# A change to a kernel

A Trainium2 kernel in Tile for eight cores. Each change is traced through the code before it is run; then its result is given, and at the end why.

## The inputs

From the reference program:

~~~python
D_MODEL = 1024
BATCH = 1
SEQ = 2048
DEPTH = 1
CHUNK = 64
D_MIX = 2 * D_MODEL
D_MLSTM = D_MIX // 2
D_CONV = D_MIX - D_MLSTM
N_HEADS = 4
HEAD_DIM = D_MLSTM // N_HEADS
CONV_WIDTH = 31
D_IN_PROJ = 5 * D_MLSTM + 2 * N_HEADS + 3 * D_CONV
EPS = 1e-6
M_INIT = -1e30
kernel_name = "hybrid_mlstm_conformer_conv_block"
_first_inputs = setup_float32
_narrow_inputs = setup_float32
_drawn_inputs = setup_float32
def setup_float32(seed: int = 0) -> dict:
    key = jax.random.key(0)
    ks = jax.random.split(key, 12)
    f32 = jnp.float32
    x = jax.random.normal(ks[0], (BATCH, SEQ, D_MODEL), f32)
    norm_g = 1.0 + 0.02 * jax.random.normal(ks[1], (DEPTH, D_MODEL), f32)
    w_in = jax.random.normal(ks[2], (DEPTH, D_MODEL, D_IN_PROJ), f32) * D_MODEL ** -0.5
    i_bias = 0.1 * jax.random.normal(ks[3], (DEPTH, N_HEADS), f32)
    f_bias = (jnp.linspace(3.0, 6.0, N_HEADS, dtype=f32)[None, :]
              + 0.1 * jax.random.normal(ks[4], (DEPTH, N_HEADS), f32))
    b_gates = jnp.concatenate([i_bias, f_bias], axis=-1)
    mh_norm_g = 1.0 + 0.02 * jax.random.normal(ks[5], (DEPTH, D_MLSTM), f32)
    conv_w = jax.random.normal(ks[6], (DEPTH, CONV_WIDTH, D_CONV), f32) * CONV_WIDTH ** -0.5
    conv_b = 0.02 * jax.random.normal(ks[7], (DEPTH, D_CONV), f32)
    conv_ln_g = 1.0 + 0.02 * jax.random.normal(ks[8], (DEPTH, D_CONV), f32)
    conv_ln_b = 0.02 * jax.random.normal(ks[9], (DEPTH, D_CONV), f32)
    w_out = jax.random.normal(ks[10], (DEPTH, D_MIX, D_MODEL), f32) * D_MIX ** -0.5
    final_norm_g = 1.0 + 0.02 * jax.random.normal(ks[11], (D_MODEL,), f32)
    return {"x": x, "norm_g": norm_g, "w_in": w_in, "b_gates": b_gates,
            "mh_norm_g": mh_norm_g, "conv_w": conv_w, "conv_b": conv_b,
            "conv_ln_g": conv_ln_g, "conv_ln_b": conv_ln_b, "w_out": w_out,
            "final_norm_g": final_norm_g}
def setup_float32(seed=0):
    import zlib
    import numpy as np
    out = dict(_first_inputs(seed))
    spreads = {}
    factors = {'norm_g': 2.764,
     'mh_norm_g': 7.209,
     'conv_b': 6.48,
     'conv_ln_g': 8.0,
     'conv_ln_b': 8.0,
     'final_norm_g': 2.828}
    for name, (base, spread) in spreads.items():
        noise = np.random.default_rng([zlib.crc32(name.encode()), seed]).standard_normal(out[name].shape)
        drawn = base * np.exp(spread * noise) if base else spread * noise
        out[name] = __import__('jax').numpy.asarray(drawn.astype(out[name].dtype))
    for name, factor in factors.items():
        out[name] = (out[name] * factor).astype(out[name].dtype)
    return out
def setup_float32(seed=0):
    out = dict(_narrow_inputs(seed))
    wider = {'mh_norm_g': 3.92, 'conv_ln_g': 5.44, 'conv_ln_b': 5.17, 'final_norm_g': 3.18}
    for name, times in wider.items():
        mean = out[name].mean()
        out[name] = (mean + times * (out[name] - mean)).astype(out[name].dtype)
    return out
def setup_float32(seed=0):
    import zlib
    import numpy as np
    out = dict(_drawn_inputs(seed))
    spreads = {}
    factors = {}
    for name, (base, spread) in spreads.items():
        noise = np.random.default_rng([zlib.crc32(name.encode()), seed]).standard_normal(out[name].shape)
        drawn = base * np.exp(spread * noise) if base else spread * noise
        out[name] = __import__('jax').numpy.asarray(drawn.astype(out[name].dtype))
    for name, factor in factors.items():
        out[name] = (out[name] * factor).astype(out[name].dtype)
    return out
def setup_inputs():
    return {k: jnp.asarray(v).astype(jnp.bfloat16) for k, v in setup_float32(0).items()}
~~~

## The kernel

This version passes the check below.

~~~python
import numpy as np
import ml_dtypes
import concourse.bass as bass
import concourse.tile as tile
from concourse import mybir
F32 = mybir.dt.float32
BF = mybir.dt.bfloat16
ACT = mybir.ActivationFunctionType
ALU = mybir.AluOpType
AX = mybir.AxisListType
GROUPS = [list(range(8))]
EPS = 1e-6
HC = ("core_a", "core_b")
def input_shard_spec():
    return {
        "conv_w": (None, None, HC),
        "conv_b": (None, HC),
        "conv_ln_g": (None, HC),
        "conv_ln_b": (None, HC),
        "mh_norm_g": (None, HC),
    }
def _const_tables():
    s = np.arange(128)
    idn = np.eye(128, dtype=np.float32)
    tri = (s[:, None] <= s[None, :]).astype(np.float32)
    neg = np.where(s[:, None] <= s[None, :], 0.0, -1e30).astype(np.float32)
    anti = np.zeros((128, 32), np.float32)
    for l in range(31):
        anti[30 - l, l] = 1.0
    mk = np.zeros((128, 16), np.float32)
    mk[s, s // 8] = 0.5
    f = np.concatenate([idn, tri, neg], 1)
    b = np.concatenate([idn, anti, mk], 1).astype(ml_dtypes.bfloat16)
    return f, b
def kernel(tc, ins, outs):
    nc = tc.nc
    pid = nc.partition_id()
    head = pid // 2
    half = pid % 2
    out = outs[0]
    x = ins["x"][0]
    win = ins["w_in"][0].rearrange("(k p) n -> p k n", p=128)
    wout_d = ins["w_out"][0].rearrange("(k p) n -> p k n", p=128)
    from contextlib import ExitStack
    with ExitStack() as es:
        P = es.enter_context(tc.tile_pool(name="main", bufs=1))
        XP = es.enter_context(tc.tile_pool(name="xp", bufs=2))
        WK = es.enter_context(tc.tile_pool(name="wk", bufs=2))
        SM = es.enter_context(tc.tile_pool(name="sm", bufs=1))
        PS = es.enter_context(tc.tile_pool(name="ps", bufs=8, space=bass.MemoryType.PSUM))
        DR = es.enter_context(tc.tile_pool(name="dr", bufs=1, space=bass.MemoryType.DRAM))
        def ps(shape, dt=F32):
            t = PS.tile([128, 512] if dt == F32 else [128, 1024], dt, tag="ps", name="ps")
            if len(shape) == 2:
                return t[:shape[0], :shape[1]]
            n = shape[1] * shape[2]
            return t[:shape[0], :n].rearrange("p (a b) -> p a b", b=shape[2])
        es.enter_context(tc.manual_schedule(engines={mybir.EngineType.PE, mybir.EngineType.DVE, mybir.EngineType.Activation, mybir.EngineType.Pool}))
        tf, tb = _const_tables()
        t_f = nc.inline_tensor(tf, name="ctabf")
        t_b = nc.inline_tensor(tb, name="ctabb")
        t_half = nc.inline_tensor(np.array([[0.0] * 128, [1.0] * 128], np.float32), name="chalf")
        def allgather(o, i, pat):
            with tc.collective(replica_groups=GROUPS, shared_outs=[o], sems=1) as cc:
                inc = cc.remote_dma_broadcast_einops(o, i, remote_sem=cc.sems[0], repeat=pat)
                cc.wait_inc(cc.sems[0], inc, acquire=[o])
        def alltoall(o, pairs, pat="R p S t -> S p R t"):
            with tc.collective(replica_groups=GROUPS, shared_outs=[o], sems=1) as cc:
                inc = 0
                for oo, ii in pairs:
                    inc += cc.remote_dma_broadcast_einops(oo, ii, remote_sem=cc.sems[0], rearrange=pat)
                cc.wait_inc(cc.sems[0], inc, acquire=[o])
        def rsqrt(o, i, n, p=128):
            nc.gpsimd.tensor_tensor(out=o, in0=i, in1=mhalf[:p, :n], op=ALU.pow)
        warm = P.tile([128, 512], BF, name="warm", tag="t_ct")
        nc.vector.memset(warm[:], 0.0)
        def warmup(n):
            pz = ps([128, 512])
            for i in range(n):
                nc.tensor.matmul(pz, warm[:, 0:128], warm[:], start=i == 0, stop=i == n - 1)
        warmup(12)
        onesf = P.tile([128, 128], F32, name="onesf")
        nc.vector.memset(onesf[:], 1.0)
        mhalf = SM.tile([128, 16], F32, name="mhalf")
        nc.vector.memset(mhalf[:], -0.5)
        va = P.tile([128, 8, 257], BF, name="va")
        nc.vector.memset(va[:, :, 256:257], 1.0)
        Z = SM.tile([128, 2, 48], BF, name="Z")
        nc.vector.memset(Z[:], 0.0)
        Pex = SM.tile([128, 9], F32, name="Pex")
        nc.vector.memset(Pex[:, 0:1], 0.0)
        cwn = SM.tile([31, 256], BF, name="cwn")
        nc.scalar.dma_start(cwn[:], ins["conv_w"][0])
        cB = P.tile([128, 176], BF, name="cB")
        nc.scalar.dma_start(cB[:], t_b[:, :])
        idb, anti, mk = cB[:, 0:128], cB[:, 128:160], cB[:, 160:176]
        gb = P.tile([128, 1024], BF, name="gb", tag="t_gb")
        nc.scalar.dma_start(gb[:], ins["norm_g"][0:1, :].partition_broadcast(128))
        xall = P.tile([128, 8, 1024], BF, name="xall", tag="xog")
        def xload(c):
            nc.sync.dma_start(xall[:, c, :], x[bass.ds(half * 1024 + c * 128, 128), :])
        wv = P.tile([128, 8, 261], BF, name="wv", tag="t_wv")
        nc.gpsimd.dma_start(wv[:, :, 256:261], win[:, :, bass.ds(head + 5120, 5)])
        xload(0)
        xload(1)
        xload(2)
        nc.sync.dma_start(wv[:, :, 0:256], win[:, :, bass.ds(head * 256 + 2048, 256)])
        xload(3)
        for c in range(4, 8):
            xload(c)
        xh = P.tile([32, 1024], BF, name="xh")
        nc.sync.dma_start(xh[:], x[bass.ds(half * 992, 32), :])
        hf = SM.tile([128, 1], F32, name="hf")
        nc.gpsimd.dma_start(hf[:], t_half[bass.ds(half, 1), :].rearrange("o p -> p o"))
        bgn = SM.tile([128, 2], BF, name="bgn")
        bgsrc = ins["b_gates"][0:1, :]
        nc.gpsimd.dma_start(bgn[:, 0:1], bgsrc[:, bass.ds(head, 1)].partition_broadcast(128))
        nc.gpsimd.dma_start(bgn[:, 1:2], bgsrc[:, bass.ds(head + 4, 1)].partition_broadcast(128))
        wall = P.tile([128, 4, 8, 256], BF, name="wall", tag="wog")
        def wload(i, off):
            w = wall[:, i] if i < 4 else P.tile([128, 8, 256], BF, name="w5", tag="t_w5")
            nc.sync.dma_start(w[:, :, :], win[:, :, bass.ds(head * 256 + off, 256)])
            return w
        pw = ps([128, 2, 32], BF)
        for m in range(2):
            nc.tensor.transpose(pw[:, m, 0:31], cwn[:, m * 128:(m + 1) * 128], anti[0:31, 0:31])
        uT = P.tile([128, 8, 1056], BF, name="uT")
        rs = SM.tile([128, 9, 2], F32, name="rs")
        G = SM.tile([128, 8, 2], F32, name="G")
        xs = [(xall[:, c, :], 128, 32 + 128 * c) for c in range(8)] + [(xh[:], 32, 0)]
        xns = {}
        def xg(i):
            xt, n, _ = xs[i]
            xns[i] = XP.tile([128, 1024], BF, name="xn", tag="xn", bufs=3)
            nc.vector.tensor_tensor(xns[i][:n, :], xt[:n, :], gb[:n, :], ALU.mult)
        def sq(i):
            xt, n, _ = xs[i]
            junk = XP.tile([128, 1024], BF, name="junk", tag="junk")
            nc.scalar.activation(junk[:n, :], xt[:n, :], ACT.Square, scale=1.0 / 32, accum_out=rs[:n, i, 0:1])
        def eps(i):
            n = xs[i][1]
            nc.vector.tensor_scalar(rs[:n, i, 0:1], rs[:n, i, 0:1], EPS, None, ALU.add)
            rsqrt(rs[:n, i, 1:2], rs[:n, i, 0:1], 1, n)
        def xn_(i):
            n = xs[i][1]
            nc.vector.tensor_scalar(xns[i][:n, :], xns[i][:n, :], rs[:n, i, 1:2], None, ALU.mult)
        def xT(i):
            _, n, col = xs[i]
            pa, pb = ps([128, 5, n], BF), ps([128, 3, n], BF)
            for k in range(8):
                nc.tensor.transpose(pa[:, k, :] if k < 5 else pb[:, k - 5, :], xns[i][:n, k * 128:(k + 1) * 128], idb[:n, :n])
            nc.vector.tensor_copy(uT[:, 0:5, col:col + n], pa)
            nc.scalar.copy(uT[:, 5:8, col:col + n], pb)
        def vproj(c):
            pv = ps([128, 261])
            for k in range(8):
                nc.tensor.matmul(pv, uT[:, k, 32 + 128 * c:160 + 128 * c], wv[:, k, :], start=k == 0, stop=k == 7)
            nc.scalar.copy(va[:, c, 0:256], pv[:, 0:256])
            nc.scalar.copy(G[:, c, :], pv[:, 256:261:4])
        warmup(4)
        xg(0)
        sq(0)
        xg(1)
        sq(1)
        eps(0)
        nc.vector.tensor_copy(Z[:, :, 8:39], pw[:, :, 0:31])
        xn_(0)
        eps(1)
        zdr = DR.tile([256, 48], BF, name="zdr")
        nc.scalar.dma_start(zdr[:].rearrange("(m p) k -> p m k", p=128), Z[:])
        wpad = P.tile([128, 16, 40], BF, name="wpad", tag="t_D")
        zv = zdr[:].rearrange("(g c) k -> c g k", c=16)
        for p_ in range(8):
            nc.sync.dma_start(wpad[p_::8, :, :], zv[:, :, 8 - p_:48 - p_])
        for c in range(9):
            if c:
                xn_(c)
            if c + 2 < 9:
                sq(c + 2)
                xg(c + 2)
            xT(c)
            if c < 2:
                warmup(3 - c)
            if c + 2 < 9:
                eps(c + 2)
            if c:
                vproj(c - 1)
        wg = wload(0, 6152)
        wa = wload(1, 5128)
        cF = P.tile([128, 384], F32, name="cF")
        nc.sync.dma_start(cF[:], t_f[:, :])
        idf, tri, neg = cF[:, 0:128], cF[:, 128:256], cF[:, 256:384]
        wk = wload(2, 1024)
        Wb = P.tile([128, 16, 40, 16], BF, name="Wb", tag="t_wb")
        for g in range(16):
            nc.gpsimd.tensor_tensor(
                out=Wb[:, g, :, :],
                in0=wpad[:, g, :].unsqueeze(2).to_broadcast([128, 40, 16]),
                in1=mk.unsqueeze(1).to_broadcast([128, 40, 16]), op=ALU.mult)
        def projT(w, m, n0, nn):
            p = ps([128, nn])
            for k in range(8):
                nc.tensor.matmul(p, w[:, k, m * 128:(m + 1) * 128], uT[:, k, n0:n0 + nn], start=k == 0, stop=k == 7)
            return p
        nc.vector.tensor_tensor(G[:], G[:], bgn[:].unsqueeze(1).to_broadcast([128, 8, 2]), ALU.add)
        Gi, Gf = G[:, :, 0], G[:, :, 1]
        e1 = SM.tile([128, 8], F32, name="e1")
        nc.scalar.activation(e1[:], Gf, ACT.Abs)
        nc.scalar.activation(e1[:], e1[:], ACT.Exp, scale=-1.0)
        nc.scalar.activation(e1[:], e1[:], ACT.Ln, bias=1.0)
        lf = SM.tile([128, 8], F32, name="lf")
        nc.vector.scalar_tensor_tensor(lf[:], Gf, 0.0, e1[:], ALU.min, ALU.subtract)
        nc.vector.tensor_tensor_scan(Pex[:, 1:9], onesf[:, 0:8], lf[:], 0.0, ALU.mult, ALU.add)
        ct = P.tile([128, 2, 8, 132], BF, name="ct", tag="t_ct")
        cg = P.tile([128, 16, 132], BF, name="cg", tag="t_cg")
        def glu(m, n):
            pg = projT(wg, m, 352 * n, 352)
            th = WK.tile([128, 512], BF, name="th", tag="th", bufs=3)
            nc.scalar.activation(th[:, 0:352], pg, ACT.Tanh, scale=0.5)
            pa = projT(wa, m, 352 * n, 352)
            nc.vector.scalar_tensor_tensor(
                ct[:, m, :, 44 * n:44 * n + 44].rearrange("c p j -> c j p"),
                th[:, 0:352].rearrange("c (j p) -> c j p", p=8), 1.0,
                pa.rearrange("c (j p) -> c j p", p=8), ALU.add, ALU.mult)
            if n == 0:
                nc.vector.tensor_scalar(ct[:, m, :, 0:4], ct[:, m, :, 0:4], hf[:], None, ALU.mult)
            if n == 2:
                for g in range(8 * m, 8 * m + 8):
                    nc.sync.dma_start(cg[:, g, :], ct[16 * (g % 8):16 * (g % 8) + 16, g // 8, :, :])
        glu(0, 0)
        pF = ps([128, 9])
        nc.tensor.matmul(pF, onesf[:], Pex[:], start=True, stop=False)
        nc.tensor.matmul(pF[:, 0:8], tri, lf[:], start=False, stop=True)
        Fs = SM.tile([128, 9], F32, name="Fs")
        nc.vector.tensor_copy(Fs[:], pF)
        ap_ = SM.tile([128, 8], F32, name="ap_")
        nc.vector.tensor_tensor(ap_[:], Gi, Fs[:, 0:8], ALU.subtract)
        glu(0, 1)
        pA = ps([8, 128])
        nc.tensor.transpose(pA, ap_[:], idf)
        aT = SM.tile([8, 128], F32, name="aT")
        nc.vector.tensor_copy(aT[:], pA)
        adr = DR.tile([8, 128], F32, name="adr")
        glu(0, 2)
        nc.scalar.dma_start(adr[:], aT[:])
        wq = wload(3, 0)
        wzc = wload(4, 7176)
        glu(1, 0)
        glu(1, 1)
        ar = P.tile([128, 1024], F32, name="ar", tag="t_ar")
        nc.scalar.dma_start(ar[:], adr[:].rearrange("(o c) t -> o (c t)", o=1).partition_broadcast(128))
        glu(1, 2)
        hm1 = SM.tile([128, 1], F32, name="hm1")
        nc.vector.tensor_scalar(hm1[:], hf[:], -1.0, 1e30, ALU.add, ALU.mult)
        cb = SM.tile([128, 256], BF, name="cb")
        nc.sync.dma_start(cb[:], ins["conv_b"][0:1, :].partition_broadcast(128))
        woz = P.tile([128, 8, 512], BF, name="woz")
        nc.sync.dma_start(woz[:, :, 0:256], win[:, :, bass.ds(head * 256 + 3072, 256)])
        nc.sync.dma_start(woz[:, :, 256:512], win[:, :, bass.ds(head * 256 + 4096, 256)])
        prm = SM.tile([128, 3, 2], BF, name="prm")
        for i, k in enumerate(("conv_ln_g", "conv_ln_b", "mh_norm_g")):
            nc.sync.dma_start(prm[:, i, :], ins[k][0].rearrange("(k p) -> p k", p=128))
        wo = P.tile([128, 16, 1024], BF, name="wout")
        for i in (2, 3, 0, 1):
            nc.sync.dma_start(wo[:, 4 * i:4 * i + 4, :], wout_d[:, 4 * i:4 * i + 4, :])
        fgb = P.tile([128, 1024], BF, name="fgb", tag="t_gb")
        nc.sync.dma_start(fgb[:], ins["final_norm_g"].rearrange("(o d) -> o d", o=1).partition_broadcast(128))
        kT = P.tile([128, 2, 1024], BF, name="kT")
        kn = P.tile([128, 8, 256], BF, name="kn", tag="t_kn")
        kw1 = P.tile([128, 8, 256], BF, name="kw1", tag="t_kw")
        cm = P.tile([128, 1024], F32, name="cm", tag="t_cm")
        nml = SM.tile([128, 1], F32, name="nml")
        w1 = SM.tile([128, 8], F32, name="w1")
        for n in range(2):
            for m in range(2):
                p = projT(wk, m, 32 + 512 * n, 512)
                if m == 0:
                    nc.scalar.activation(kT[:, m, 512 * n:512 * n + 512], p, ACT.Copy, scale=1.0 / 16)
                else:
                    nc.vector.tensor_scalar(kT[:, m, 512 * n:512 * n + 512], p, 1.0 / 16, None, ALU.mult)
            if n == 0:
                nc.vector.tensor_tensor_scan(cm[:], ar[:], ar[:], -1e30, ALU.max, ALU.max)
                nc.vector.tensor_scalar(nml[:], cm[:, 1023:1024], -1.0, None, ALU.mult)
                nc.scalar.activation(w1[:], ap_[:], ACT.Exp, bias=nml[:])
        lng2 = SM.tile([128, 2, 2], F32, name="lng2")
        nc.vector.tensor_scalar(lng2[:], prm[:, 0:2, :], 0.5, None, ALU.mult)
        lng4 = SM.tile([128, 2, 2], F32, name="lng4")
        nc.vector.tensor_scalar(lng4[:], prm[:, 0:2, :], 0.25, None, ALU.mult)
        mhg = SM.tile([128, 2], F32, name="mhg")
        nc.vector.tensor_scalar(mhg[:], prm[:, 2, :], 0.5, None, ALU.mult)
        def kt(c):
            pk = ps([128, 2, 128], BF)
            for d in range(2):
                nc.tensor.transpose(pk[:, d, :], kT[:, d, c * 128:(c + 1) * 128], idb)
            nc.scalar.copy(kn[:, c, :], pk)
            nc.vector.tensor_scalar(kw1[:, c, :], kn[:, c, :], w1[:, c:c + 1], None, ALU.mult)
        y = P.tile([128, 8, 256], BF, name="y", tag="t_y")
        for b in range(4):
            p = ps([128, 512])
            for gi in range(4):
                g = 4 * b + gi
                for s in range(5):
                    nc.tensor.matmul(
                        p[:, gi * 128:(gi + 1) * 128], cg[:, g, 4 - s:132 - s],
                        Wb[:, g, 8 * s:8 * s + 8, :].rearrange("p q c -> p (q c)"),
                        start=s == 0, stop=s == 4)
            for gi in range(4):
                g = 4 * b + gi
                nc.vector.tensor_tensor(
                    y[:, :, 16 * g:16 * g + 16],
                    p[:, gi * 128:(gi + 1) * 128].rearrange("j (q c) -> j q c", q=8),
                    cb[:, 16 * g:16 * g + 16].unsqueeze(1).to_broadcast([128, 8, 16]), ALU.add)
            kt(2 * b)
            kt(2 * b + 1)
        st = SM.tile([128, 8, 2], F32, name="st")
        bss = SM.tile([128, 8, 6], F32, name="bss")
        for q in range(8):
            nc.vector.bn_stats(bss[:, q, :], y[:, q, :])
        for q in range(8):
            nc.vector.bn_aggr(st[:, q, :], bss[:, q, :])
        sta = SM.tile([128, 4, 2, 16], F32, name="sta")
        allgather(sta[:].rearrange("p h a f -> p (h a) f"), st[:].rearrange("p q f -> p (q f)"), "R p f -> S p R f")
        qT = P.tile([128, 2, 1024], BF, name="qT")
        def qproj(m, n):
            p = projT(wq, m, 32 + 512 * n, 512)
            nc.scalar.copy(qT[:, m, 512 * n:512 * n + 512], p)
        qproj(0, 0)
        Cx = P.tile([128, 516], BF, name="Cx")
        for d in range(2):
            pC = ps([128, 257])
            for c in range(8):
                nc.tensor.matmul(pC, kw1[:, c, d * 128:(d + 1) * 128], va[:, c, :], start=c == 0, stop=c == 7)
            nc.vector.tensor_copy(Cx[:, d * 257:(d + 1) * 257], pC)
        nc.vector.tensor_tensor(Cx[:, 514:516].bitcast(F32), cm[:, 1023:1024], Fs[:, 8:9], ALU.add)
        Cr8 = P.tile([128, 8, 516], BF, name="Cr8", tag="xog")
        allgather(Cr8[:], Cx[:], "R p f -> S p R f")
        Cr = P.tile([128, 516], BF, name="Cr")
        nc.sync.dma_start(Cr[:].unsqueeze(1), Cr8[:, bass.ds(head * 2, 1), :])
        qproj(1, 0)
        qproj(0, 1)
        qproj(1, 1)
        sel = SM.tile([128, 4, 16], F32, name="sel")
        nc.vector.tensor_tensor(sel[:], sta[:, :, 1, :], sta[:, :, 0, :], ALU.subtract)
        nc.vector.scalar_tensor_tensor(sel[:], sel[:], hf[:], sta[:, :, 0, :], ALU.mult, ALU.add)
        sv = sel[:].rearrange("p h (q f) -> p f q h", f=2)
        mv = SM.tile([128, 2, 8], F32, name="mv")
        nc.vector.tensor_reduce(mv[:, 0, :], sv[:, 0], AX.X, ALU.add)
        nc.vector.tensor_scalar(mv[:, 0, :], mv[:, 0, :], 0.25, None, ALU.mult)
        dm = SM.tile([128, 8, 4], F32, name="dm")
        nc.vector.tensor_tensor(dm[:], sv[:, 0], mv[:, 0, :].unsqueeze(2).to_broadcast([128, 8, 4]), ALU.subtract)
        nc.vector.tensor_tensor(dm[:], dm[:], dm[:], ALU.mult)
        nc.vector.tensor_tensor(dm[:], dm[:], sv[:, 1], ALU.add)
        nc.vector.tensor_reduce(mv[:, 1, :], dm[:], AX.X, ALU.add)
        nc.vector.tensor_scalar(mv[:, 1, :], mv[:, 1, :], 0.25, EPS, ALU.mult, ALU.add)
        lr = SM.tile([128, 8], F32, name="lr")
        rsqrt(lr[:], mv[:, 1, :], 8)
        late = P.tile([128, 4, 2, 1024], BF, name="late", tag="wog")
        szc = late[:, 0]
        yn = late[:, 1].rearrange("p a (b c) -> p (a b) c", c=256)
        cT = late[:, 2]
        rc = late[:, 3].rearrange("p m (P R t) -> p m P R t", P=2, R=8)
        cTs = cT.rearrange("p m (P S t) -> p m P S t", P=2, S=8)
        def zcproj(m, n):
            p = projT(wzc, m, 32 + 512 * n, 512)
            th = WK.tile([128, 512], BF, name="th", tag="th", bufs=3)
            nc.scalar.activation(th[:], p, ACT.Tanh, scale=0.5)
            nc.vector.scalar_tensor_tensor(szc[:, m, 512 * n:512 * n + 512], th[:], 1.0, p, ALU.add, ALU.mult)
        def silu_m(m):
            pq = ps([128, 8, 128], BF)
            for q in range(8):
                nc.tensor.transpose(pq[:, q, :], yn[:, q, m * 128:(m + 1) * 128], idb)
            pt = pq.rearrange("p q j -> p j q")
            tv = WK.tile([128, 1024], BF, name="tv", bufs=1)
            th2 = WK.tile([128, 1024], BF, name="th2", bufs=1)
            nc.scalar.activation(th2[:].rearrange("p (j q) -> p j q", q=8), pt, ACT.Tanh, scale=lng2[:, 0, m:m + 1], bias=lng2[:, 1, m:m + 1])
            nc.vector.tensor_scalar(tv[:].rearrange("p (j q) -> p j q", q=8), pt, lng4[:, 0, m:m + 1], lng4[:, 1, m:m + 1], ALU.mult, ALU.add)
            nc.vector.tensor_tensor(tv[:], tv[:], szc[:, m, :], ALU.mult)
            nc.vector.tensor_scalar(th2[:], th2[:], 1.0, None, ALU.add)
            nc.vector.tensor_tensor(cT[:, m, :], th2[:], tv[:], ALU.mult)
        zcproj(0, 0)
        for q in range(8):
            nc.vector.tensor_scalar(yn[:, q, :], y[:, q, :], mv[:, 0, q:q + 1], lr[:, q:q + 1], ALU.subtract, ALU.mult)
        Mcb = SM.tile([128, 9], F32, name="Mcb")
        nc.vector.scalar_tensor_tensor(Mcb[:, 0:1], Cr[:, 514:516].bitcast(F32), hf[:], hm1[:], ALU.mult, ALU.add)
        nc.vector.tensor_scalar(cm[:], cm[:], Mcb[:, 0:1], None, ALU.max)
        nc.vector.tensor_copy(Mcb[:, 1:9], cm[:].rearrange("p (c t) -> p c t", t=128)[:, :, 127])
        w2 = SM.tile([128, 8], F32, name="w2")
        nc.vector.tensor_tensor(w2[:], ap_[:], Mcb[:, 1:9], ALU.subtract)
        so = SM.tile([128, 8], F32, name="so")
        nc.vector.tensor_tensor(so[:], Mcb[:, 0:8], Mcb[:, 1:9], ALU.subtract)
        zcproj(0, 1)
        nc.scalar.activation(w2[:], w2[:], ACT.Exp)
        nc.scalar.activation(so[:], so[:], ACT.Exp)
        rb = P.tile([128, 8, 128], BF, name="rb", tag="t_rb")
        cmv = cm[:].rearrange("p (c t) -> p c t", t=128)
        for c in range(8):
            nc.scalar.activation(rb[:, c, :], cmv[:, c, :], ACT.Exp, scale=-1.0, bias=Mcb[:, c:c + 1])
        nm = P.tile([128, 8, 128], F32, name="nm", tag="t_ar")
        nc.vector.scalar_tensor_tensor(nm[:], cmv, -1.0, neg.unsqueeze(1).to_broadcast([128, 8, 128]), ALU.mult, ALU.add)
        D = P.tile([128, 8, 128], BF, name="D", tag="t_D")
        silu_m(0)
        kw2 = P.tile([128, 8, 256], BF, name="kw2")
        for c in range(7):
            nc.vector.tensor_scalar(kw2[:, c, :], kn[:, c, :], w2[:, c:c + 1], None, ALU.mult)
        Cf = P.tile([128, 2, 257], F32, name="Cf")
        Cb = P.tile([128, 8, 2, 257], BF, name="Cb", tag="xog")
        nc.vector.tensor_scalar(Cf[:].rearrange("p a b -> p (a b)"), Cr[:, 0:514], hf[:], None, ALU.mult)
        nc.scalar.copy(Cb[:, 0], Cf[:])
        zcproj(1, 0)
        for c in range(8):
            nc.scalar.activation(D[:, c, :], nm[:, c, :], ACT.Exp, bias=ap_[:, c:c + 1])
        zcproj(1, 1)
        qs = P.tile([128, 2, 1024], BF, name="qs", tag="t_kw")
        wT = P.tile([128, 8, 128], BF, name="wT")
        for h4 in range(2):
            p = ps([128, 4, 128])
            for ci in range(4):
                c = 4 * h4 + ci
                for d in range(2):
                    nc.tensor.matmul(p[:, ci, :], kT[:, d, c * 128:(c + 1) * 128], qT[:, d, c * 128:(c + 1) * 128], start=d == 0, stop=d == 1)
            nc.vector.tensor_tensor(wT[:, 4 * h4:4 * h4 + 4, :], D[:, 4 * h4:4 * h4 + 4, :], p, ALU.mult)
        silu_m(1)
        pM = ps([128, 8])
        for c in range(8):
            nc.tensor.transpose(pM[:, c:c + 1], cm[0:1, c * 128:(c + 1) * 128], idf[0:1, 0:1])
        em = SM.tile([128, 8], F32, name="em")
        def rec(c):
            for d in range(2):
                pC = ps([128, 257])
                nc.tensor.matmul(pC, kw2[:, c, d * 128:(d + 1) * 128], va[:, c, :], start=True, stop=True)
                nc.vector.scalar_tensor_tensor(Cf[:, d, :], Cf[:, d, :], so[:, c:c + 1], pC, ALU.mult, ALU.add)
            nc.scalar.copy(Cb[:, c + 1], Cf[:])
        ssq = SM.tile([128, 8], F32, name="ssqh")
        Dn = SM.tile([128, 8], F32, name="Dn")
        fac = SM.tile([128, 8], F32, name="fac")
        hmTt = P.tile([128, 2, 2, 8, 64], BF, name="hmTt", tag="t_cm")
        hmT = [hmTt[:, i] for i in range(2)]
        rh = [P.tile([128, 2, 8, 64], BF, name=f"rh{i}") for i in range(2)]
        thos, szs, hzs = {}, {}, {}
        def oz(c):
            p = ps([128, 512])
            for k in range(8):
                nc.tensor.matmul(p, uT[:, k, 32 + 128 * c:160 + 128 * c], woz[:, k, :], start=k == 0, stop=k == 7)
            tho = thos[c] = WK.tile([128, 512], BF, name="tho", tag="th", bufs=3)
            nc.scalar.activation(tho[:], p, ACT.Tanh, scale=0.5)
            sz = szs[c] = WK.tile([128, 256], BF, name="sz", bufs=3)
            nc.vector.scalar_tensor_tensor(sz[:], tho[:, 256:512], 1.0, p[:, 256:512], ALU.add, ALU.mult)
        def num(c):
            tho, sz = thos[c], szs[c]
            pn = ps([128, 257])
            nc.tensor.matmul(pn, wT[:, c, :], va[:, c, :], start=True, stop=False)
            for d in range(2):
                nc.tensor.matmul(pn, qs[:, d, c * 128:(c + 1) * 128], Cb[:, c, d, :], start=False, stop=d == 1)
            n_ = WK.tile([128, 256], BF, name="n_")
            nc.vector.scalar_tensor_tensor(n_[:], tho[:, 0:256], 1.0, pn[:, 0:256], ALU.add, ALU.mult)
            jk = WK.tile([128, 256], BF, name="jk")
            nc.scalar.activation(jk[:], n_[:], ACT.Square, scale=1.0 / 16, accum_out=ssq[:, c:c + 1])
            sl = slice(c, c + 1)
            nc.vector.scalar_tensor_tensor(Dn[:, sl], pn[:, 256:257], pn[:, 256:257], em[:, sl], ALU.mult, ALU.max)
            nc.vector.scalar_tensor_tensor(ssq[:, sl], Dn[:, sl], 4 * EPS, ssq[:, sl], ALU.mult, ALU.add)
            rsqrt(fac[:, sl], ssq[:, sl], 1)
            hz = hzs[c] = WK.tile([128, 256], BF, name="hz")
            nc.vector.scalar_tensor_tensor(hz[:], n_[:], fac[:, sl], sz[:], ALU.mult, ALU.mult)
        def tr(c):
            hz = hzs[c]
            pt = ps([128, 2, 128], BF)
            for d in range(2):
                nc.tensor.transpose(pt[:, d, :], hz[:, d * 128:(d + 1) * 128], idb)
            hv = hmT[c // 4].rearrange("p d (c s) t -> p d c (s t)", s=2)
            nc.scalar.activation(hv[:, 0, c % 4, :], pt[:, 0, :], ACT.Copy, scale=mhg[:, 0:1])
            nc.scalar.activation(hv[:, 1, c % 4, :], pt[:, 1, :], ACT.Copy, scale=mhg[:, 1:2])
        def send(pi):
            alltoall(rh[pi][:], [(rh[pi][:, d], hmT[pi][:, d]) for d in range(2)])
        pp = {}
        def op_conv(pi):
            for nh in range(2):
                pp[pi, nh] = ps([128, 512])
                for kt in range(8):
                    l = rc[:, kt % 2, pi, 2 * (kt // 2):2 * (kt // 2) + 2, :].rearrange("p a t -> p (a t)")
                    nc.tensor.matmul(pp[pi, nh], l, wo[:, 8 + kt, nh * 512:(nh + 1) * 512], start=kt == 0, stop=False)
        def op_hm(pi):
            xr = xrt[:, pi]
            yf = P.tile([128, 1024], F32, name=f"yf{pi}", tag=("t_ct", "t_cg")[pi])
            s2 = SM.tile([128, 4], F32, name=f"s2{pi}")
            jk2 = XP.tile([128, 1024], BF, name="jk2", tag="junk")
            for nh in range(2):
                cs = slice(nh * 512, (nh + 1) * 512)
                for kt in range(8):
                    l = rh[pi][:, kt % 2, 2 * (kt // 2):2 * (kt // 2) + 2, :].rearrange("p a t -> p (a t)")
                    nc.tensor.matmul(pp[pi, nh], l, wo[:, kt, cs], start=False, stop=kt == 7)
                nc.vector.tensor_tensor(yf[:, cs], pp[pi, nh], xr[:, cs], ALU.add)
                nc.scalar.activation(jk2[:, cs], yf[:, cs], ACT.Square, scale=1.0 / 32, accum_out=s2[:, nh:nh + 1])
            nc.vector.scalar_tensor_tensor(s2[:, 2:3], s2[:, 0:1], EPS, s2[:, 1:2], ALU.add, ALU.add)
            rsqrt(s2[:, 3:4], s2[:, 2:3], 1)
            yo = P.tile([128, 1024], BF, name=f"yo{pi}", tag=("t_rb", "t_D")[pi])
            nc.vector.scalar_tensor_tensor(yo[:], yf[:], s2[:, 3:4], fgb[:], ALU.mult, ALU.mult)
            return yo
        og = [P.tile([128, 8, 1024], BF, name=f"og{i}", tag=("xog", "t_wb")[i]) for i in range(2)]
        def gather(pi, yo):
            allgather(og[pi][:], yo[:], "R p d -> S p R d")
            for a in range(2):
                r0 = a * 1024 + pi * 512
                nc.sync.dma_start(
                    out[0, r0:r0 + 512, :].rearrange("(R i) d -> i R d", R=8),
                    og[pi][64 * a:64 * a + 64, :, :])
        alltoall(late[:, 3], [(rc[:, m, pi], cTs[:, m, pi]) for m in range(2) for pi in range(2)])
        rec(0)
        oz(0)
        nc.vector.tensor_tensor(em[:], Fs[:, 0:8], pM, ALU.add)
        nc.scalar.activation(em[:], em[:], ACT.Exp, scale=-2.0)
        rec(1)
        for d in range(2):
            nc.vector.tensor_tensor(qs[:, d, :], qT[:, d, :], rb[:].rearrange("p c t -> p (c t)"), ALU.mult)
        oz(1)
        rec(2)
        num(0)
        xrt = P.tile([128, 2, 1024], BF, name="xrt", tag="t_kn")
        for pi in range(2):
            for a in range(2):
                nc.sync.dma_start(xrt[64 * a:64 * a + 64, pi, :], x[bass.ds(pid * 64 + (a * 1024 + pi * 512), 64), :])
        oz(2)
        rec(3)
        num(1)
        tr(0)
        oz(3)
        rec(4)
        num(2)
        tr(1)
        oz(4)
        rec(5)
        num(3)
        tr(2)
        oz(5)
        rec(6)
        num(4)
        tr(3)
        send(0)
        oz(6)
        num(5)
        tr(4)
        oz(7)
        num(6)
        tr(5)
        num(7)
        op_conv(0)
        tr(6)
        tr(7)
        send(1)
        y0 = op_hm(0)
        gather(0, y0)
        op_conv(1)
        y1 = op_hm(1)
        gather(1, y1)
~~~

## The check

Each version is built for the chip and then run in the instruction-level simulator with its race detector on. The run must end, and the outputs must be finite and agree with the reference within bounds. A version can fail by a data race, a semaphore race, a deadlock, NaN or inf, wrong values, a read of memory that it has not written, or a refusal by the build. The simulator fills memory that was never written with NaN and refuses most reads of bytes that still belong to an earlier tile. Tile gives a tile its slot at its first write; tiles of one tag take their slots in the order in which the code first writes them, while other ready work may be reordered; a deadlock over slots is found when the kernel is built. The race detector takes semaphore waits and drains, with what follows from them, as order. Queue order serves between TensorE's matmuls and transposes, except in the row-tile case below; on another engine it does not order a compute instruction's write after an earlier compute instruction's read, whatever the distance. It also counts as data races, when nothing orders them, two engines on one PSUM bank and 32-partition quadrant, reads included; two matmuls from different row tiles of one tiling mode into one bank and quadrant; and two Pool instructions in which different Q7 cores both read or both write the same 16 partitions, the cores being counted from each operand's start partition. A wait on an engine's compute instruction covers its earlier compute instructions. Most reads of SBUF or PSUM bytes last written under another tensor's name are refused, padding included.

## Change 1, to the kernel above

~~~diff
--- before.py
+++ after.py
@@ -116,9 +116,8 @@
         bgsrc = ins["b_gates"][0:1, :]
         nc.gpsimd.dma_start(bgn[:, 0:1], bgsrc[:, bass.ds(head, 1)].partition_broadcast(128))
         nc.gpsimd.dma_start(bgn[:, 1:2], bgsrc[:, bass.ds(head + 4, 1)].partition_broadcast(128))
-        wall = P.tile([128, 4, 8, 256], BF, name="wall", tag="wog")
         def wload(i, off):
-            w = wall[:, i] if i < 4 else P.tile([128, 8, 256], BF, name="w5", tag="t_w5")
+            w = P.tile([128, 8, 256], BF, name=f"w{i}", tag=f"wog{i}")
             nc.sync.dma_start(w[:, :, :], win[:, :, bass.ds(head * 256 + off, 256)])
             return w
         pw = ps([128, 2, 32], BF)
@@ -243,8 +242,8 @@
         adr = DR.tile([8, 128], F32, name="adr")
         glu(0, 2)
         nc.scalar.dma_start(adr[:], aT[:])
-        wq = wload(3, 0)
-        wzc = wload(4, 7176)
+        wzc = wload(3, 7176)
+        wq = wload(4, 0)
         glu(1, 0)
         glu(1, 1)
         ar = P.tile([128, 1024], F32, name="ar", tag="t_ar")
@@ -316,15 +315,22 @@
         bss = SM.tile([128, 8, 6], F32, name="bss")
         for q in range(8):
             nc.vector.bn_stats(bss[:, q, :], y[:, q, :])
+        szc = P.tile([128, 2, 1024], BF, name="szc", tag="wog0")
+        yn = P.tile([128, 8, 256], BF, name="yn", tag="wog1")
+        cT = P.tile([128, 2, 1024], BF, name="cT", tag="wog2")
+        rct = P.tile([128, 2, 1024], BF, name="rct", tag="wog3")
+        rc = rct[:].rearrange("p m (P R t) -> p m P R t", P=2, R=8)
+        cTs = cT[:].rearrange("p m (P S t) -> p m P S t", P=2, S=8)
+        def zcproj(m, n):
+            p = projT(wzc, m, 32 + 512 * n, 512)
+            th = WK.tile([128, 512], BF, name="th", tag="th", bufs=3)
+            nc.scalar.activation(th[:], p, ACT.Tanh, scale=0.5)
+            return lambda: nc.vector.scalar_tensor_tensor(szc[:, m, 512 * n:512 * n + 512], th[:], 1.0, p, ALU.add, ALU.mult)
+        z00 = zcproj(0, 0)
         for q in range(8):
             nc.vector.bn_aggr(st[:, q, :], bss[:, q, :])
         sta = SM.tile([128, 4, 2, 16], F32, name="sta")
         allgather(sta[:].rearrange("p h a f -> p (h a) f"), st[:].rearrange("p q f -> p (q f)"), "R p f -> S p R f")
-        qT = P.tile([128, 2, 1024], BF, name="qT")
-        def qproj(m, n):
-            p = projT(wq, m, 32 + 512 * n, 512)
-            nc.scalar.copy(qT[:, m, 512 * n:512 * n + 512], p)
-        qproj(0, 0)
         Cx = P.tile([128, 516], BF, name="Cx")
         for d in range(2):
             pC = ps([128, 257])
@@ -336,9 +342,7 @@
         allgather(Cr8[:], Cx[:], "R p f -> S p R f")
         Cr = P.tile([128, 516], BF, name="Cr")
         nc.sync.dma_start(Cr[:].unsqueeze(1), Cr8[:, bass.ds(head * 2, 1), :])
-        qproj(1, 0)
-        qproj(0, 1)
-        qproj(1, 1)
+        z00()
         sel = SM.tile([128, 4, 16], F32, name="sel")
         nc.vector.tensor_tensor(sel[:], sta[:, :, 1, :], sta[:, :, 0, :], ALU.subtract)
         nc.vector.scalar_tensor_tensor(sel[:], sel[:], hf[:], sta[:, :, 0, :], ALU.mult, ALU.add)
@@ -354,17 +358,16 @@
         nc.vector.tensor_scalar(mv[:, 1, :], mv[:, 1, :], 0.25, EPS, ALU.mult, ALU.add)
         lr = SM.tile([128, 8], F32, name="lr")
         rsqrt(lr[:], mv[:, 1, :], 8)
-        late = P.tile([128, 4, 2, 1024], BF, name="late", tag="wog")
-        szc = late[:, 0]
-        yn = late[:, 1].rearrange("p a (b c) -> p (a b) c", c=256)
-        cT = late[:, 2]
-        rc = late[:, 3].rearrange("p m (P R t) -> p m P R t", P=2, R=8)
-        cTs = cT.rearrange("p m (P S t) -> p m P S t", P=2, S=8)
-        def zcproj(m, n):
-            p = projT(wzc, m, 32 + 512 * n, 512)
-            th = WK.tile([128, 512], BF, name="th", tag="th", bufs=3)
-            nc.scalar.activation(th[:], p, ACT.Tanh, scale=0.5)
-            nc.vector.scalar_tensor_tensor(szc[:, m, 512 * n:512 * n + 512], th[:], 1.0, p, ALU.add, ALU.mult)
+        zcproj(0, 1)()
+        z10 = zcproj(1, 0)
+        for q in range(8):
+            nc.vector.tensor_scalar(yn[:, q, :], y[:, q, :], mv[:, 0, q:q + 1], lr[:, q:q + 1], ALU.subtract, ALU.mult)
+        z10()
+        zcproj(1, 1)()
+        qT = P.tile([128, 2, 1024], BF, name="qT")
+        def qproj(m, n):
+            p = projT(wq, m, 32 + 512 * n, 512)
+            nc.scalar.copy(qT[:, m, 512 * n:512 * n + 512], p)
         def silu_m(m):
             pq = ps([128, 8, 128], BF)
             for q in range(8):
@@ -377,9 +380,7 @@
             nc.vector.tensor_tensor(tv[:], tv[:], szc[:, m, :], ALU.mult)
             nc.vector.tensor_scalar(th2[:], th2[:], 1.0, None, ALU.add)
             nc.vector.tensor_tensor(cT[:, m, :], th2[:], tv[:], ALU.mult)
-        zcproj(0, 0)
-        for q in range(8):
-            nc.vector.tensor_scalar(yn[:, q, :], y[:, q, :], mv[:, 0, q:q + 1], lr[:, q:q + 1], ALU.subtract, ALU.mult)
+        qproj(0, 0)
         Mcb = SM.tile([128, 9], F32, name="Mcb")
         nc.vector.scalar_tensor_tensor(Mcb[:, 0:1], Cr[:, 514:516].bitcast(F32), hf[:], hm1[:], ALU.mult, ALU.add)
         nc.vector.tensor_scalar(cm[:], cm[:], Mcb[:, 0:1], None, ALU.max)
@@ -388,28 +389,29 @@
         nc.vector.tensor_tensor(w2[:], ap_[:], Mcb[:, 1:9], ALU.subtract)
         so = SM.tile([128, 8], F32, name="so")
         nc.vector.tensor_tensor(so[:], Mcb[:, 0:8], Mcb[:, 1:9], ALU.subtract)
-        zcproj(0, 1)
         nc.scalar.activation(w2[:], w2[:], ACT.Exp)
         nc.scalar.activation(so[:], so[:], ACT.Exp)
-        rb = P.tile([128, 8, 128], BF, name="rb", tag="t_rb")
+        kw2 = P.tile([128, 8, 256], BF, name="kw2")
+        for c in range(7):
+            nc.gpsimd.tensor_scalar(kw2[:, c, :], kn[:, c, :], w2[:, c:c + 1], None, ALU.mult)
+        silu_m(0)
         cmv = cm[:].rearrange("p (c t) -> p c t", t=128)
-        for c in range(8):
-            nc.scalar.activation(rb[:, c, :], cmv[:, c, :], ACT.Exp, scale=-1.0, bias=Mcb[:, c:c + 1])
         nm = P.tile([128, 8, 128], F32, name="nm", tag="t_ar")
         nc.vector.scalar_tensor_tensor(nm[:], cmv, -1.0, neg.unsqueeze(1).to_broadcast([128, 8, 128]), ALU.mult, ALU.add)
+        qproj(1, 0)
         D = P.tile([128, 8, 128], BF, name="D", tag="t_D")
-        silu_m(0)
-        kw2 = P.tile([128, 8, 256], BF, name="kw2")
-        for c in range(7):
-            nc.vector.tensor_scalar(kw2[:, c, :], kn[:, c, :], w2[:, c:c + 1], None, ALU.mult)
+        for c in range(8):
+            nc.scalar.activation(D[:, c, :], nm[:, c, :], ACT.Exp, bias=ap_[:, c:c + 1])
+        silu_m(1)
+        qproj(0, 1)
         Cf = P.tile([128, 2, 257], F32, name="Cf")
         Cb = P.tile([128, 8, 2, 257], BF, name="Cb", tag="xog")
         nc.vector.tensor_scalar(Cf[:].rearrange("p a b -> p (a b)"), Cr[:, 0:514], hf[:], None, ALU.mult)
         nc.scalar.copy(Cb[:, 0], Cf[:])
-        zcproj(1, 0)
+        rb = P.tile([128, 8, 128], BF, name="rb", tag="t_rb")
         for c in range(8):
-            nc.scalar.activation(D[:, c, :], nm[:, c, :], ACT.Exp, bias=ap_[:, c:c + 1])
-        zcproj(1, 1)
+            nc.scalar.activation(rb[:, c, :], cmv[:, c, :], ACT.Exp, scale=-1.0, bias=Mcb[:, c:c + 1])
+        qproj(1, 1)
         qs = P.tile([128, 2, 1024], BF, name="qs", tag="t_kw")
         wT = P.tile([128, 8, 128], BF, name="wT")
         for h4 in range(2):
@@ -419,11 +421,12 @@
                 for d in range(2):
                     nc.tensor.matmul(p[:, ci, :], kT[:, d, c * 128:(c + 1) * 128], qT[:, d, c * 128:(c + 1) * 128], start=d == 0, stop=d == 1)
             nc.vector.tensor_tensor(wT[:, 4 * h4:4 * h4 + 4, :], D[:, 4 * h4:4 * h4 + 4, :], p, ALU.mult)
-        silu_m(1)
         pM = ps([128, 8])
         for c in range(8):
             nc.tensor.transpose(pM[:, c:c + 1], cm[0:1, c * 128:(c + 1) * 128], idf[0:1, 0:1])
         em = SM.tile([128, 8], F32, name="em")
+        nc.vector.tensor_tensor(em[:], Fs[:, 0:8], pM, ALU.add)
+        nc.scalar.activation(em[:], em[:], ACT.Exp, scale=-2.0)
         def rec(c):
             for d in range(2):
                 pC = ps([128, 257])
@@ -503,11 +506,9 @@
                 nc.sync.dma_start(
                     out[0, r0:r0 + 512, :].rearrange("(R i) d -> i R d", R=8),
                     og[pi][64 * a:64 * a + 64, :, :])
-        alltoall(late[:, 3], [(rc[:, m, pi], cTs[:, m, pi]) for m in range(2) for pi in range(2)])
+        alltoall(rct[:], [(rc[:, m, pi], cTs[:, m, pi]) for m in range(2) for pi in range(2)])
         rec(0)
         oz(0)
-        nc.vector.tensor_tensor(em[:], Fs[:, 0:8], pM, ALU.add)
-        nc.scalar.activation(em[:], em[:], ACT.Exp, scale=-2.0)
         rec(1)
         for d in range(2):
             nc.vector.tensor_tensor(qs[:, d, :], qT[:, d, :], rb[:].rearrange("p c t -> p (c t)"), ALU.mult)
~~~

### Trace

**Step 1. The hunks.**
- a: `wall` (tag "wog") goes. Each `wload(i, off)` makes its own [128, 8, 256] BF tile under tag `wog{i}`, bufs=1.
- b: `wzc` becomes load 3 (wog3) and `wq` load 4 (wog4).
- c: `szc`, `yn`, `cT`, `rct` become four tiles on wog0 to wog3. `zcproj` returns its last DVE operation as a lambda. `z00 = zcproj(0, 0)` goes before `bn_aggr`, and `qT`/`qproj(0, 0)` leave.
- d: three `qproj` calls leave and `z00()` enters.
- e: `late` goes. `zcproj(0,1)()`, `z10`, the `yn` loop, `z10()` and `zcproj(1,1)()` come before the definition of `qproj`.
- f: `qproj(0,0)` takes the place of `zcproj(0,0)` and the `yn` loop.
- g: `kw2` moves to Pool. `silu_m(0)`, `nm`, `D`, `silu_m(1)`, `Cf`/`Cb`, `rb` and the `qproj` calls are reordered.
- h: `em` is computed right after `pM`.
- i: the all-to-all output is `rct[:]`.

**Step 2. Space and shapes.** One [128, 8, 256] BF tile is 8·256·2 = 4096 bytes per partition. Before, wog took 16384 and t_w5 4096. Now five tags take 4096 each, 20480 again. `szc`, `cT` and `rct` are 2·1024·2 = 4096 bytes and `yn` is 8·256·2 = 4096, so no tag grows. `projT` indexes `w[:, k, m*128:(m+1)*128]`, valid on the tile itself.

**Step 3. Does each wog tag hand over safely?**
- wog0: `wg` is last read by the PE in `glu(1, 2)`. `szc` is first written by `z00()`, later in program order.
- wog1: `wa` is also last read in `glu(1, 2)`. `yn` is first written after `lr`.
- wog2: `wk` is last read by the four `kT` projections. `cT` is first written in `silu_m(0)`.
- wog3: `wzc` is last read by `zcproj(1, 1)`. `rct` is first written by the all-to-all, after both `silu_m` calls.
- wog4: only `wq`.

Every old reader precedes the new first writer, so no tile waits on a reader queued behind it. The load swap matters here: had `wq` stayed on wog3, its last read would be `qproj(1, 1)`, also before the all-to-all.

**Step 4. Can a peer write `rct` while this core's PE still reads `wzc`?** The bytes arrive from other cores, so a local release alone would not hold a peer back. The code declares `shared_outs=[o]` with `o = rct[:]`, then `cc.wait_inc(cc.sems[0], inc, acquire=[o])`. `Cr8` has the same shape of hand-over, with peers writing into the slot that held `xall`. The output is now a whole tile, so its only earlier owner is `wzc`. All cores build one program, so the address is common. The increments come from four broadcasts, m and pi each 0 and 1, summed into `inc`, and one wait takes the sum. The four `rc[:, m, pi]` pieces cover 2·2·8·64 = 2048 elements, all of `rct`. The declaration closes the question; what lies inside the collective is not printed.

**Step 5. Deferred lambdas.** `th` and `p` are locals of each call, so nothing binds late. Between `z00 = zcproj(0, 0)` and `z00()` the ps tag gets two new tiles (`pC`, d = 0 and 1) against eight banks, and the th tag none against three buffers. Between `z10` and `z10()` no tile of either tag is made. `p` is read by ACT (Tanh) and then by DVE. DVE also needs `th`, the Tanh output, so the two readers of that bank are ordered by data.

**Step 6. Is `szc`, `yn` or `cT` read unwritten?** `zcproj(m, n)` fills `szc[:, m, 512n:512n+512]` for (0,0), (0,1), (1,0) and (1,1), all before `silu_m(0)`. The `yn` loop writes q = 0 to 7, 256 columns each, also before it. `silu_m(0)` and `silu_m(1)` write `cT[:, m, :]` whole. The all-to-all comes after both, under the names that were written.

**Step 7. Engine order, since PE, DVE, ACT and Pool are scheduled by hand.** Is there a cycle?
- DVE: `z00()`, the `sel` chain (which waits on `sta`), (0,1), the `yn` loop, `z10()`, (1,1), `Mcb`, `cm`, `w2`, `so`, `silu_m(0)`, `nm`, `silu_m(1)`, `Cf`, `wT`, `em`.
- ACT: the four Tanh, the (0,0) copy, Exp of `w2` and `so`, `silu_m(0)`, the (1,0) copy, `D`, `silu_m(1)`, the (0,1) copy, `Cb[:, 0]`, `rb`, the (1,1) copy, `em`.
- PE: zc(0,0), `pC`, zc(0,1), zc(1,0), zc(1,1), q(0,0), the `silu_m(0)` transposes, q(1,0), and so on.

Each wait points to something earlier in the text. `Cb` waits for the slot of `Cr8`, whose reader is the `Cr` DMA, issued long before. `st` and `Cx` need nothing from `z00()`. No cycle appears.

**Step 8. `kw2` on Pool.** `nc.gpsimd.tensor_scalar(kw2[:, c, :], kn[:, c, :], w2[:, c:c + 1], None, ALU.mult)` has every operand in SBUF, so the ban on PSUM for GpSimd, which the Trainium skill states, is not touched. The scalar is fp32 [128, 1] and the data BF. The Trainium skill lists no per-opcode operand table for Pool `tensor_scalar`, so legality here rests on ordinary elementwise support. Seven instructions, c = 0 to 6, start at partition 0 with 128 partitions, so each Q7 core stays on its own sixteen. Its neighbours are `rsqrt(lr...)` before and `rsqrt(fac...)` later, also from partition 0. `w2` comes from ACT earlier, and `rec(0)` to `rec(6)` read exactly the seven written slices. `xrt` on t_kn must wait for these Pool reads of `kn`; that is a tracked release, and the readers precede it.

**Step 9. Remaining moved names.** `qT` is written in four pieces before the `wT` loop. `cmv` is defined before `nm` and still there for `rb`. `cm` is final after the max with `Mcb[:, 0:1]`, ahead of `nm`, `rb` and `pM`. `hmTt` reuses t_cm only in `tr(0)`, after all of them. `rb` is whole before `qs`, and `qs` takes t_kw after `kw1` is done in the `pC` matmuls. `em` reads `pM` after its eight transposes and frees the bank earlier. D (after `wpad`), `nm` (after `ar`) and `tv`/`th2` with bufs=1 keep their order.

**Step 10. Values.** `zcproj`, `silu_m` and `em` keep their formulas. Only the engine of `kw2` changes, a BF product with an fp32 scalar, so at most a rounding difference.

**Step 11. Weighing.** No fault is found. The riskiest new access is the remote write of `rct` over `wzc`; it is closed by `shared_outs=[o]` with `zcproj(1, 1)()` standing before the all-to-all. The smaller doubt is a refusal of the Pool `tensor_scalar`. The forecast is a pass.

Verdict before the run: it passes the check (chance of passing: 88 in 100).

### Result

The version passed the check.

## Why change 1 passed

A near version deadlocked:

~~~text
concourse.bass_interp.DeadlockException: Deadlock detected!
Tile xrt_1218 (needed by I-1219, InstDMACopy from kernel.py::522) is waiting for a slot of tag 't_kn' of pool 'main' (bufs=1); all of that tag's slots are held by kn_673.
Tile late_878 (needed by I-933, InstTensorScalarPtr from kernel.py::329) is waiting for a slot of tag 'wog' of pool 'main' (bufs=1); all of that tag's slots are held by wall_170.
Tile th_989 (needed by I-990, InstActivation from kernel.py::328) is waiting for a slot of tag 'th' (without tag= or offset=, a tile's tag is its name) of pool 'wk' (bufs=3); all of that tag's slots are held by th_888, th_957, th_969.
[cut]
~~~

From that version to this one:

~~~diff
--- before.py
+++ after.py
@@ -117,7 +117,6 @@
         nc.gpsimd.dma_start(bgn[:, 0:1], bgsrc[:, bass.ds(head, 1)].partition_broadcast(128))
         nc.gpsimd.dma_start(bgn[:, 1:2], bgsrc[:, bass.ds(head + 4, 1)].partition_broadcast(128))
-        wall = P.tile([128, 4, 8, 256], BF, name="wall", tag="wog")
         def wload(i, off):
-            w = wall[:, i] if i < 4 else P.tile([128, 8, 256], BF, name="w5", tag="t_w5")
+            w = P.tile([128, 8, 256], BF, name=f"w{i}", tag=f"wog{i}")
             nc.sync.dma_start(w[:, :, :], win[:, :, bass.ds(head * 256 + off, 256)])
             return w
@@ -244,6 +243,6 @@
         glu(0, 2)
         nc.scalar.dma_start(adr[:], aT[:])
-        wq = wload(3, 0)
-        wzc = wload(4, 7176)
+        wzc = wload(3, 7176)
+        wq = wload(4, 0)
         glu(1, 0)
         glu(1, 1)
@@ -317,10 +316,10 @@
         for q in range(8):
             nc.vector.bn_stats(bss[:, q, :], y[:, q, :])
-        late = P.tile([128, 4, 2, 1024], BF, name="late", tag="wog")
-        szc = late[:, 0]
-        yn = late[:, 1].rearrange("p a (b c) -> p (a b) c", c=256)
-        cT = late[:, 2]
-        rc = late[:, 3].rearrange("p m (P R t) -> p m P R t", P=2, R=8)
-        cTs = cT.rearrange("p m (P S t) -> p m P S t", P=2, S=8)
+        szc = P.tile([128, 2, 1024], BF, name="szc", tag="wog0")
+        yn = P.tile([128, 8, 256], BF, name="yn", tag="wog1")
+        cT = P.tile([128, 2, 1024], BF, name="cT", tag="wog2")
+        rct = P.tile([128, 2, 1024], BF, name="rct", tag="wog3")
+        rc = rct[:].rearrange("p m (P R t) -> p m P R t", P=2, R=8)
+        cTs = cT[:].rearrange("p m (P S t) -> p m P S t", P=2, S=8)
         def zcproj(m, n):
             p = projT(wzc, m, 32 + 512 * n, 512)
@@ -508,5 +507,5 @@
                     out[0, r0:r0 + 512, :].rearrange("(R i) d -> i R d", R=8),
                     og[pi][64 * a:64 * a + 64, :, :])
-        alltoall(late[:, 3], [(rc[:, m, pi], cTs[:, m, pi]) for m in range(2) for pi in range(2)])
+        alltoall(rct[:], [(rc[:, m, pi], cTs[:, m, pi]) for m in range(2) for pi in range(2)])
         rec(0)
         oz(0)
~~~

The easiest place to break was the hand-over of the weight slots. `z00()` now writes `szc` before any `qproj` has read `wq`. With bufs=1, a tile cannot take its slot until the last reader of the old tile is done.

What keeps it right is `w = P.tile([128, 8, 256], BF, name=f"w{i}", tag=f"wog{i}")`, with `szc`, `yn`, `cT` and `rct` on wog0 to wog3. `szc` then waits only for `wg`, whose last reads are in `glu(1, 2)`. `wq` sits alone on wog4.

The near version kept one `wall`, with `wq` as its fourth part, and one `late` on the same tag. Its message says `late_878`, needed by I-933, waits for "wog", held by `wall_170`. I-933 is likely the DVE write in `z00()`. `wall` is free only after `qproj(1, 1)`. On the PE that stands behind the `silu_m(0)` transposes, which read `yn`, a part of `late`: a cycle. `th_989` is likely the fourth Tanh, short of a buffer because the earlier three wait for that same DVE write. `xrt_1218` stands further down, waiting for `kn_673`.

The check's text says that a slot is given at a tile's first write, and the message names the whole tile `wall_170` as the holder. The original kernel kept one `late` safely, because all four `qproj` calls preceded `zcproj(0, 0)`.

On a chip. No chip run of this version is shown, and a pass in the simulator leaves that open.

The trace in hindsight. The forecast was right. Step 3 decided it: it set each tag's last old reader against the new first writer and closed with "no tile waits on a reader queued behind it".

One false remark there: "The load swap matters here". With `wq` on wog3, `rct` would wait for `qproj(1, 1)`, which precedes the all-to-all, so slot order does not need the swap.

Step 4's "one wait takes the sum" is false: by default `cc.wait_inc` executes nothing, and later accesses to the acquired buffer wait. How a peer's push is held off `wzc` rests on unprinted collective code.

Step 8 left Pool `tensor_scalar` open; the result settles that the build accepts it.

To carry over. When a write into a reused tag is moved earlier, list every reader of the whole old tile, all its slices included, and check that none is queued behind work needing the new tile.
